# A change to a kernel

A Trainium2 kernel in raw Bass. Each change is traced through the code before it is run; then its result is given, and at the end why.

## The inputs

From the reference program:

~~~python
D_MODEL = 1024
BATCH = 1
SEQ = 256
DEPTH = 2
PLE_DIM = 256
EPS = 1e-6
N_ATTN_HEADS = 8
N_BUCKETS = 32
MAX_DISTANCE = 128
SC_WIDTH = D_MODEL // 2
CONV_WIDTH = 3
SWA_HEADS = N_ATTN_HEADS
SWA_KV_HEADS = 2
SWA_HEAD_DIM = (D_MODEL // 2) // SWA_HEADS
SWA_WINDOW = 128
SWA_BLOCK = 128
SWA_Q_WIDTH = SWA_HEADS * SWA_HEAD_DIM
SWA_KV_WIDTH = SWA_KV_HEADS * SWA_HEAD_DIM
D_IN_EVEN = 3 * SC_WIDTH + SWA_Q_WIDTH + 2 * SWA_KV_WIDTH
MOBA_HEADS = N_ATTN_HEADS
MOBA_HEAD_DIM = D_MODEL // MOBA_HEADS
MOBA_BLOCK = 256
MOBA_TOPK = 3
MOBA_Q_CHUNK = 32
D_FF = ((8 * D_MODEL // 3 + 127) // 128) * 128
N_EXPERTS = 8
TOP_K = 2
D_FF_EXPERT = 7 * D_MODEL // 2
N_EVEN = (DEPTH + 1) // 2
N_ODD = DEPTH // 2
kernel_name = "hybrid_conv_swa_moba_moe_trunk"
_drawn_inputs = setup_inputs
def setup_inputs(seed: int = 0) -> dict:
    key = jax.random.key(seed)
    ks = iter(jax.random.split(key, 40))
    f32 = jnp.float32
    def dense(shape, fan_in):
        return jax.random.normal(next(ks), shape, f32) * (fan_in ** -0.5)
    def gain(shape):
        return 1.0 + 0.05 * jax.random.normal(next(ks), shape, f32)
    return {
        "x": jax.random.normal(next(ks), (BATCH, SEQ, D_MODEL), f32),
        "p": jax.random.normal(next(ks), (DEPTH, BATCH, SEQ, PLE_DIM), f32),
        "rel_bias": 0.5 * jax.random.normal(next(ks), (N_BUCKETS, N_ATTN_HEADS), f32),
        "final_norm": gain((D_MODEL,)),
        "e_norm_mix": gain((N_EVEN, D_MODEL)),
        "e_w_in": dense((N_EVEN, D_MODEL, D_IN_EVEN), D_MODEL),
        "e_conv_w": dense((N_EVEN, CONV_WIDTH, SC_WIDTH), CONV_WIDTH),
        "e_sinks": 0.5 * jax.random.normal(next(ks), (N_EVEN, SWA_HEADS), f32),
        "e_w_out": dense((N_EVEN, SC_WIDTH + SWA_Q_WIDTH, D_MODEL), SC_WIDTH + SWA_Q_WIDTH),
        "e_norm_ffn": gain((N_EVEN, D_MODEL)),
        "e_ffn_gate": dense((N_EVEN, D_MODEL, D_FF), D_MODEL),
        "e_ffn_up": dense((N_EVEN, D_MODEL, D_FF), D_MODEL),
        "e_ffn_down": dense((N_EVEN, D_FF, D_MODEL), D_FF),
        "e_norm_ple": gain((N_EVEN, D_MODEL)),
        "e_ple_gate": dense((N_EVEN, D_MODEL, D_MODEL), D_MODEL),
        "e_ple_proj": dense((N_EVEN, PLE_DIM, D_MODEL), PLE_DIM),
        "o_norm_mix": gain((N_ODD, D_MODEL)),
        "o_w_qkv": dense((N_ODD, D_MODEL, 3 * D_MODEL), D_MODEL),
        "o_w_o": dense((N_ODD, D_MODEL, D_MODEL), D_MODEL),
        "o_norm_ffn": gain((N_ODD, D_MODEL)),
        "o_router": dense((N_ODD, D_MODEL, N_EXPERTS), D_MODEL),
        "o_exp_gate": dense((N_ODD, N_EXPERTS, D_MODEL, D_FF_EXPERT), D_MODEL),
        "o_exp_up": dense((N_ODD, N_EXPERTS, D_MODEL, D_FF_EXPERT), D_MODEL),
        "o_exp_down": dense((N_ODD, N_EXPERTS, D_FF_EXPERT, D_MODEL), D_FF_EXPERT),
        "o_norm_ple": gain((N_ODD, D_MODEL)),
        "o_ple_gate": dense((N_ODD, D_MODEL, D_MODEL), D_MODEL),
        "o_ple_proj": dense((N_ODD, PLE_DIM, D_MODEL), PLE_DIM),
    }
def setup_inputs(seed=0):
    import zlib
    import numpy as np
    out = dict(_drawn_inputs(seed))
    spreads = {}
    factors = {'e_sinks': 4.742, 'o_norm_ple': 66.872, 'e_norm_ple': 3.262, 'o_norm_mix': 2.96}
    for name, (base, spread) in spreads.items():
        noise = np.random.default_rng([zlib.crc32(name.encode()), seed]).standard_normal(out[name].shape)
        drawn = base * np.exp(spread * noise) if base else spread * noise
        out[name] = jnp.asarray(drawn.astype(out[name].dtype))
    for name, factor in factors.items():
        out[name] = (out[name] * factor).astype(out[name].dtype)
    return out
~~~

## The kernel

This version passes the check below. Parts that the changes do not touch are left out, as marked.

~~~python
from contextlib import ExitStack
import numpy as np
import concourse.bass as bass
from concourse import mybir
F32 = mybir.dt.float32
F32R = mybir.dt.float32r
I32 = mybir.dt.int32
U32 = mybir.dt.uint32
ALU = mybir.AluOpType
ACT = mybir.ActivationFunctionType
AX = mybir.AxisListType.X
P = 128
SEQ, D, HEADS, BUCKETS, PLE = 256, 1024, 8, 32, 256
TT = SEQ // P
KC = D // P
# ... lines 16 to 25 left out
EXPERTS, TOP_K, D_FFE = 8, 2, 3584
CUT = 7 * P
BLOCKS = D_FFE // CUT
PARTS = CUT // P
UP = 2 * CUT
# ... lines 31 to 39 left out
TILE = 2048
RAW, HI, LO = 6, 4, 3
# ... lines 42 to 81 left out
def trunk(nc, x, p, rel_bias, final_norm, e_norm_mix, e_w_in, e_conv_w, e_sinks, e_w_out,
# ... lines 83 to 90 left out
    with ExitStack() as ctx:
        def sb(name, shape, dt=F32):
            return ctx.enter_context(nc.sbuf_tensor(name, shape, dt))
        def sem(name):
            return ctx.enter_context(nc.semaphore(name))
# ... lines 96 to 100 left out
        x_hi = sb("x_hi", [P, KC, SEQ], F32R)
# ... lines 102 to 109 left out
        zeros_r = sb("zeros_r", [P, P], F32R)
# ... lines 111 to 180 left out
        R = lambda a, n: route[:, a:a + n]
# ... lines 182 to 191 left out
        before = cst[:, C_BEFORE:C_EIDX].rearrange("p (e f) -> p e f", e=E)
        eidx = cst[:, C_EIDX:C_STACK]
        count, over, orank, erank, room = R(116, 8), R(124, 8), R(132, 8), R(140, 8), R(148, 8)
# ... lines 195 to 218 left out
        bank = [banks[i // 2][:, i % 2 * HALF:(i % 2 + 1) * HALF] for i in range(8)]
# ... lines 220 to 225 left out
        hi_made, lo_made, tile_used = sem("hi_made"), sem("lo_made"), sem("tile_used")
# ... lines 227 to 260 left out
        hidT_ready, hidT_hi_made, hidT_lo_made = sem("hidT_ready"), sem("hidT_hi_made"), sem("hidT_lo_made")
        y_ready = sem("y_ready")
        y_made, scatter_ready = sem("y_made"), sem("scatter_ready")
# ... lines 264 to 269 stand in the diff
        ranked, pool_step, count_ready, xg_free = sem("ranked"), sem("pool_step"), sem("count_ready"), sem("xg_free")
        xg_scattered, xg_loaded = sem("xg_scattered"), sem("xg_loaded")
        y_stored, y_rows_stored, y_gathered = sem("y_stored"), sem("y_rows_stored"), sem("y_gathered")
# ... lines 273 to 281 left out
        def tile_at(i, j=None, b=None):
            n = MOE_T - SKIP + i
            if j is not None:
                n = n + DUO_TILES * j
            return n if b is None else n + STEP_TILES * b
# ... lines 287 to 292 stand in the diff
        def chunk_of(q):
            first = q // 2 * 2 * P
            return slice(first + q % 2, first + 2 * P, 2) if q < PARTS - 1 else slice(first, first + P)
        def step_no(j, b, more=1):
            return b + more if j is None else BLOCKS * j + b + more
# ... lines 298 to 314 left out
        def wait_sum(eng, done, b, n):
            eng.wait_ge(*((tile_used, n + 1) if b == 3 else (sum_ready, 3 * done + (b if done == 4 else BANKS.index(b)) + 1)))
        @block.sync
        def _(sp):
            def load(n, src, slot=None):
                if slot is not None or n >= RAW:
                    sp.wait_ge(lo_made, n - RAW + 1)
                slot = n % RAW if slot is None else slot
                sp.dma_start(raw[:, slot, 0:src.shape[1] * src.shape[2]].rearrange("p (c n) -> p c n", c=src.shape[1]), src)\
# ... lines 324 to 328 left out
            for t in range(TT):
                sp.dma_start(h[:, t], x[0, t * P:(t + 1) * P, :]).then_inc(x_loaded[t], 16)
# ... lines 331 to 364 left out
            eu = o_exp_up[0].rearrange("e (c p) (b n) -> e b p c n", p=P, n=CUT)
# ... lines 366 to 368 left out
            def up(w, e, of, k, i, j, b):
                load(tile_at(i, j, b), w[e, of, :, 2 * k:2 * k + 2], slot=(MOE_T - SKIP + i) % RAW)
            def down(e, of, k, i, j, b):
                load(tile_at(i, j, b), ed[e, of, k] if k < 3 else ed_last[e, of], slot=(MOE_T - SKIP + i) % RAW)
            def second_half(wide, small, of, j, b):
# ... lines 374 to 380 stand in the diff
                down(small_was, of_was, 0, 5, j, b)
                up(eu, wide, of, 1, 6, j, b)
                down(small_was, of_was, 1, 7, j, b)
                up(eu, wide, of, 2, 8, j, b)
                up(eu, wide, of, 3, 9, j, b)
                up(eg, small, of, 0, 10, j, b)
                up(eg, small, of, 1, 11, j, b)
                down(small_was, of_was, 2, 12, j, b)
# ... lines 389 to 401 stand in the diff
            for k in range(4):
                up(eu, 0, 0, k, 8 + k, None, None)
            sp.wait_ge(ids_ready, 1)
            first_small = sp.value_load(job_int[0:1, MOST:MOST + 1], min_val=0, max_val=EXPERTS - 1)
            for k in range(4):
                up(eg, first_small, 0, k, 12 + k, None, None)
            second_half(0, first_small, 0, None, None)
            last = last_duo(sp)
            with sp.Fori(0, last) as j:
                wide, small = wide_of(j), small_of(j)
                blocks(wide, small, j)
                sp.wait_ge(jobs_ready, 1)
# ... lines 414 to 420 stand in the diff
            for i in range(4):
                load(DUO_TILES * nj + (GATE1_T + i), rows_of(o_ple_gate[0], i), slot=(GATE1_T + i) % RAW)
            for b in range(4):
                t, half = b // 2, b % 2
                cols = slice(half * HALF, (half + 1) * HALF)
                sp.wait_ge(late_out if t else early_out, half + 1)
                sp.dma_start(out[0, t * P:(t + 1) * P, cols], xn[:, t, cols]).then_inc(out_stored, 16)
            sp.wait_ge(out_stored, 16 * 4)
        @block.gpsimd
        def _(pool):
# ... lines 431 to 463 left out
            def fill_slots():
# ... lines 465 to 472 left out
                for q, of in enumerate((pos1, gate)):
                    for t in range(TT):
                        ins = pool.tensor_tensor(terms[:, q, t], of_slot, of[:, t].unsqueeze(1).broadcast_to((P, slots, E)), ALU.mult)
# ... lines 476 to 510 left out
            def route_rows():
# ... lines 512 to 531 left out
                pool.wait_ge(y_stored, 32 * last + 32)
# ... lines 533 to 540 left out
                pool.wait_ge(fold_ready, BLOCKS * last + BLOCKS)
# ... lines 542 to 554 left out
        def _(act):
# ... lines 556 to 559 left out
            def split(n, at=None, rounds=None, size=TILE):
# ... lines 561 to 563 left out
                act.activation(w_hi[:, at % HI, 0:size], raw[:, at % RAW, 0:size], ACT.Copy).then_inc(hi_made, 1)
            def load_table(use, function):
                act.activation(table_probe[:, use:use + 1], cst[0:1, 0:1], function)
            def step(n, at=None, rounds=None):
                act.wait_ge(tile_used, n + 1)
                split(n + HI if at is None else None, None if at is None else at + HI, rounds)
# ... lines 570 to 606 left out
            def attention(layer, lead, extra, late=lambda hd: None):
                first = layer * HEADS
                def exponentials(hd):
                    a = first + hd
                    s, st = score[:, a % 2], stat[:, a % 2]
# ... lines 612 to 615 left out
                    act.activation(s[:, P:DIAGS], s[:, P:DIAGS], ACT.Exp, bias=st[:, 1, 1:2],
                                   accum_out=st[:, 2, 1:2]).then_inc(exp_made, 1)
# ... lines 618 to 651 left out
            act.wait_ge(tile_used, Q0_T + 2)
# ... lines 653 to 655 left out
            act.wait_ge(tile_used, KV_T + 1)
# ... lines 657 to 670 left out
            def conv_copy(n):
                act.wait_ge(tile_used, CONV_T + n + 1)
# ... lines 673 to 701 left out
            def ffn_block(b, n, cols=HALF, ups=2):
                count = TT * b
# ... lines 704 to 707 left out
                for t in range(TT):
                    if b:
                        act.wait_ge(hid_made, count)
# ... lines 711 to 779 left out
            act.dma_start(y_dram[(DUOS - 1) * P:MOST * P, :].rearrange("(j p) d -> p j d", p=P),
                          zero_rows.unsqueeze(1).broadcast_to((P, EXTRA + 1, D))).then_inc(y_stored, 16)
            act.dma_start(y_dram[SMALL_ROWS + (DUOS - 1) * SMALL:, :].rearrange("(j p) d -> p j d", p=SMALL),
                          zero_rows[0:SMALL].unsqueeze(1).broadcast_to((SMALL, EXTRA + 1, D))).then_inc(y_stored, 16)
# ... lines 784 to 790 left out
            def qkv_tile(i):
                act.wait_ge(tile_used, QKV_T + i + 1)
                if i == 2:
                    act.wait_ge(xg_zeroed, 16)
                    act.wait_ge(y_stored, 32)
# ... lines 796 to 803 left out
                split(QKV_T + i + HI)
            def beside1(hd):
                for i in qkv_beside(hd):
                    qkv_tile(i)
                if hd >= HEADS - 2:
                    step(OUT1_T + hd - HEADS + 2)
# ... lines 810 to 813 left out
            step(OUT1_T + 2)
# ... lines 815 to 824 left out
            step(OUT1_T + 3)
            load_table(3, ACT.Silu)
            def projected(b):
                act.wait_ge(*((tile_used, PROJ1_T + 1) if b == 3 else (proj_ready, b + 1)))
                act.activation(proj1[:, b], bank[b][:, :], ACT.Copy).then_inc(proj_made, 1)
            def gathered(half, j=None):
                act.wait_ge(gather_ready, half + 1 if j is None else 3 * j + (half + 1))
                src = bank[half + (4 if j is None else 0)]
                for k in range(4 * half, 4 * half + 4):
                    ins = act.activation(x_hi[:, k, 0:P], src[:, k % 4 * P:(k % 4 + 1) * P], ACT.Copy,
# ... lines 835 to 842 left out
            def used(i, j, b):
                act.wait_ge(tile_used, tile_at(i, j, b) + 1)
            def split_at(i, j, b, final=False):
                r = (MOE_T - SKIP + i) // RAW
                if j is not None:
                    r = r + (DUO_TILES // RAW) * j
                split(None, MOE_T - SKIP + i, r if b is None else r + (STEP_TILES // RAW) * b, size_of(i, b is None, final))
            def st(i, j, b, final=False):
                used(i, j, b)
                split_at(i + HI, j, b, final)
            def silu_wide(j, b):
                if b is not None or j is not None:
                    act.wait_ge(hidT_ready, step_no(j, b, 0))
                act.activation(in_halves(hid), gate_out, ACT.Silu).then_inc(e_silu_made, 1)
            def turned_wide(j, b):
                act.wait_ge(hidT_ready, 1 if b is None else step_no(j, b))
                act.activation(hidT_hi, turned.rearrange("p (c t) -> p c t", t=P), ACT.Copy).then_inc(hidT_hi_made, 1)
            def gate_copy():
                act.activation(in_halves(gate_s), gate_out, ACT.Copy).then_inc(s_copied, 1)
            def up_copy():
                act.activation(in_halves(up_s), up_out, ACT.Copy).then_inc(s_copied, 1)
            def silu_small(j, b):
                act.wait_ge(fold_ready, step_no(j, b, 0))
                act.activation(silu_s, gate_fold, ACT.Silu).then_inc(s_silu_made, 1)
            def high_small(j, b):
                act.wait_ge(s_hid_made, step_no(j, b, 0))
                act.activation(hid_two[:, :, 0:SMALL], hid_s.rearrange("p (c t) -> p c t", c=PARTS), ACT.Copy).then_inc(s_hi_made, 1)
            def y_wide(j, used_no):
# ... lines 871 to 878 stand in the diff
                    gathered(0, j + 1)
                if placing:
                    act.wait_ge(pickT_ready, 1)
                    act.activation(place, bank[0], ACT.Copy).then_inc(place_made, 1)
                st(18, j, b)
                if turn_next:
                    gathered(1, j + 1)
                st(19, j, b)
                st(20, j, b)
# ... lines 888 to 898 stand in the diff
                    act.wait_ge(y_stored, 32 * j + 32)
                    y_wide(j, tile_at(22, j, BLOCKS - 1))
                st(1, j, b)
                silu_small(j, b)
                st(2, j, b)
                high_small(j, b)
                st(3, j, b)
                silu_wide(j, b)
                if first:
                    act.wait_ge(y_made, 2 * j + 2)
                    act.dma_start(y_dram[bass.ds(j * P, P), :], y_sb).then_inc(y_stored, 16)
                st(4, j, b)
                st(5, j, b)
                if first:
                    gathered_small(j + 1)
                for i in range(6, 12):
# ... lines 915 to 927 stand in the diff
                silu_wide(None, None)
                st(8, None, None)
                st(9, None, None)
                gathered_small()
                for i in range(10, 14):
# ... lines 933 to 939 stand in the diff
            projected(1)
            gathered(1)
            step(PROJ1_T)
# ... lines 943 to 946 left out
            with act.Fori(0, last) as j:
                with act.Fori(1, BLOCKS - 1) as b:
                    block(b, j)
                block(BLOCKS - 1, j, turn_next=True)
                block(BLOCKS, j, first=True)
# ... lines 952 to 969 stand in the diff
            n = GATE1_T + DUO_TILES * nj
            norm(5, lambda: step(n - 1, GATE1_T - 1, (GATE1_T - 1 + HI) // RAW + (DUO_TILES // RAW) * nj))
# ... lines 972 to 974 left out
        def _(pe):
# ... lines 976 to 980 left out
            def w_tile(slot, n):
                return [w.rearrange("p (c n) -> p c n", n=n) for w in (w_hi[:, slot % HI], w_lo[:, slot % LO])]
            def both(pair, *at):
                return [t[at] for t in pair]
            XHL, MHL = (x_hi, x_lo), (m_hi, m_lo)
            ALL = slice(None)
            def wait_tile(n):
                pe.wait_ge(lo_made, n + 1)
# ... lines 989 to 992 left out
            def up_tile(n, b, slot=None, norm=None, between=None):
                wait_tile(n)
                w = w_tile(n if slot is None else slot, 2 * P)
                def part(f, ks, start):
                    for k in ks:
                        dst = bank[b][:, f * SEQ:(f + 1) * SEQ]
                        for i, (s, m) in enumerate(PASSES):
                            mm = pe.matmul(dst, both(w, ALL, k, slice(f * P, (f + 1) * P))[s], both(XHL, ALL, k)[m],
                                           start=start and (k, i) == (0, 0), stop=(k, i) == (KC - 1, 2), skip_group_check=True)
                    if (f, ks[-1]) == (1, KC - 1):
                        mm.then_inc(tile_used, 1)
# ... lines 1004 to 1009 left out
                def with_high(ks):
                    for k in ks:
                        pe.wait_ge(x_hi_made, KC * norm + k + 1)
                        for f in range(2):
                            for s in (1, 0):
                                pe.matmul(bank[b][:, f * SEQ:(f + 1) * SEQ], w[s][:, k, f * P:(f + 1) * P], x_hi[:, k],
                                          start=(k, f, s) == (0, 0, 1), stop=False, skip_group_check=True)
                def with_low(ks):
                    for k in ks:
                        wait_chunks(norm, k)
                        for f in range(2):
                            mm = pe.matmul(bank[b][:, f * SEQ:(f + 1) * SEQ], w[0][:, k, f * P:(f + 1) * P], x_lo[:, k],
                                           start=False, stop=k == KC - 1, skip_group_check=True)
# ... lines 1023 to 1027 left out
                with_low(range(KC // 2, KC)).then_inc(tile_used, 1)
# ... lines 1029 to 1035 left out
            def down_tile(n, a, c0, b0, start, stop, slot=None, last=False, chunks=(0, 1), before=None, banks=BANKS):
                wait_tile(n)
                w = w_tile(n if slot is None else slot, D)
                for pos, b in enumerate(banks):
# ... lines 1040 to 1042 left out
                    for kk in chunks:
                        three(bank[b0 + b][:, :], both(a, ALL, c0 + kk, slice(t * P, (t + 1) * P)),
                              both(w, ALL, kk, slice(half * HALF, (half + 1) * HALF)),
                              start and kk == 0, stop and kk == 1,
                              None if kk == 0 else tile_used if b == 3 else sum_ready if last else None)
# ... lines 1048 to 1126 left out
            for i in range(2):
# ... lines 1128 to 1142 left out
                mm.then_inc(tile_used, 1)
# ... lines 1144 to 1195 left out
            def gate_up_pair(n, first, ks, cols, norm=None):
                for part, c in enumerate(ks):
                    wait_tile(n + part)
                    w = w_tile(n + part, cols)
                    if norm is not None and part == 0:
# ... lines 1201 to 1213 left out
                        mm.then_inc(tile_used, 1)
# ... lines 1215 to 1229 left out
            def ffn_down(n, parity, c, first=False, last=False):
                wait_tile(n)
                w = w_tile(n, D)
                for b in BANKS:
# ... lines 1234 to 1239 left out
                    if b == 3:
                        mm.then_inc(tile_used, 1)
# ... lines 1242 to 1282 left out
            def gate(i, n, at):
# ... lines 1284 to 1289 left out
                hi, lo = w_tile(at, D)
# ... lines 1291 to 1305 left out
                mm.then_inc(tile_used, 1)
# ... lines 1307 to 1413 left out
            def turn_wide(j, b):
                pe.wait_ge(e_hid_made, 1 if b is None else step_no(j, b))
# ... lines 1416 to 1418 left out
            def fold_small(j, b):
                pe.wait_ge(s_copied, 2 * step_no(j, b, 0))
                for dst, src in ((gate_fold, gate_s), (up_fold, up_s)):
                    for q in range(PARTS):
                        mm = pe.matmul(dst[:, q * SMALL:(q + 1) * SMALL], src[:, chunk_of(q)], stacked[:, :], start=True, stop=True)
                mm.then_inc(fold_ready, 1)
            def up_tiles(i):
                at = MOE_T - SKIP + i
                return [w.rearrange("p (c n) -> p c n", n=CUT) for w in (w_hi[:, at % HI, 0:UP], w_lo[:, at % LO, 0:UP])]
            def wide_up(first, k, i, j, b, rows=None):
                hi, lo = up_tiles(i)
                def product(x, w, start=False, stop=False):
                    for kk in range(2):
                        for f in range(2):
                            mm = pe.matmul(bank[first + f][:, 0:CUT // 2], x[:, 2 * k + kk, 0:P], w[:, kk, f * (CUT // 2):(f + 1) * (CUT // 2)],
                                           start=start and kk == 0, stop=stop and kk == 1, skip_group_check=True)
                    return mm
                wait_high(tile_at(i, j, b))
                if rows is not None and k % 2 == 0:
                    pe.wait_ge(xg_hi_made, 3 * rows + (k // 2 + 1))
                product(x_hi, hi, start=k == 0)
                if rows is not None and k % 2 == 0:
                    pe.wait_ge(xg_lo_made, 3 * rows + (k // 2 + 1))
                product(x_lo, hi)
                wait_tile(tile_at(i, j, b))
                product(x_hi, lo, stop=k == 3).then_inc(tile_used, 1)
            def small_up(first, k, i, j, b):
                hi, lo = up_tiles(i)
                def product(w, start=False, stop=False):
                    for kk in range(2):
                        for f in range(2):
                            mm = pe.matmul(bank[first + f][:, 0:CUT // 2], x_two[:, 2 * k + kk, :], w[:, kk, f * (CUT // 2):(f + 1) * (CUT // 2)],
                                           start=start and kk == 0, stop=stop and kk == 1, skip_group_check=True)
                    return mm
                wait_high(tile_at(i, j, b))
# ... lines 1454 to 1472 stand in the diff
                    wait_tile(tile_at(i, j, b))
                    for half in range(2):
                        product(half, 1, 0)
                        product(half, 0, 1, end=True).then_inc(tile_used if half else y_ready, 1)
                    return
                for half in range(2):
                    product(half, 1, 0)
# ... lines 1480 to 1490 stand in the diff
                        mm = pe.matmul(bank[4 + half], hid_two[:, 2 * k + kk, :], w[m][:, kk, half * HALF:(half + 1) * HALF],
                                       start=False, stop=end, skip_group_check=True)
                    return mm
                if k == 0:
# ... lines 1495 to 1507 stand in the diff
                    turn_rows(j + 1)
                if placing:
                    pe.wait_ge(s_copied, 2 * step_no(j, b) - 1)
                    pe.wait_ge(pick_made, 4 * TT)
                    for q in range(2):
                        for t in range(TT):
                            mm = pe.transpose(bank[0][:, (2 * q + t) * P:(2 * q + t + 1) * P], pick_g[:, q, t], ident)
                    mm.then_inc(pickT_ready, 1)
                wide_down(1, 18, j, b)
# ... lines 1517 to 1529 stand in the diff
                wide_up(0, 0, 0, j, b)
                wide_up(0, 1, 1, j, b)
                fold_small(j, b)
                wide_up(0, 2, 2, j, b)
                wide_up(0, 3, 3, j, b)
                pe.wait_ge(s_hid_made, step_no(j, b, 0))
                wide_up(2, 0, 4, j, b)
# ... lines 1537 to 1542 stand in the diff
                wide_up(2, 1, 6, j, b)
                small_down(1, 7, j, b)
                wide_up(2, 2, 8, j, b)
                wide_up(2, 3, 9, j, b)
                pe.wait_ge(e_silu_made, step_no(j, b))
# ... lines 1548 to 1553 stand in the diff
                small_down(2, 12, j, b)
# ... lines 1555 to 1561 stand in the diff
            pe.wait_ge(proj_made, 2)
            for k in range(4):
                wide_up(0, k, 4 + k, None, None, rows=0)
            pe.wait_ge(proj_made, 4)
            for k in range(4):
                wide_up(2, k, 8 + k, None, None)
                if k == 1:
                    gather_small()
# ... lines 1570 to 1596 stand in the diff
        @block.vector
        def _(ve):
            steps = [0]
# ... lines 1600 to 1603 left out
            def split(n, at=None, size=TILE):
                at = n if at is None else at
                if at is not n or n >= LO:
                    ve.wait_ge(tile_used, n - LO + 1)
                ve.wait_ge(hi_made, n + 1)
                ve.tensor_tensor(w_lo[:, at % LO, 0:size], raw[:, at % RAW, 0:size], w_hi[:, at % HI, 0:size], ALU.subtract)\
# ... lines 1610 to 1628 left out
            def lows(i, halves=(0, 1), pairs=(0, 1)):
                for k in [4 * half + c for half in halves for c in range(2 * pairs[0], 2 * pairs[-1] + 2)]:
                    ve.wait_ge(x_hi_made, KC * i + k // 2 * 2 + 2)
                    if i == 4:
                        if k % 2 == 0:
                            ve.tensor_tensor(x_lo[:, k:k + 2, :], bank[TURN_BANKS[i][k // 2]][:, :].rearrange("p (k t) -> p k t", k=2),
                                             x_hi[:, k:k + 2, :], ALU.subtract).then_inc(x_lo_made, 2)
                        continue
                    src = bank[TURN_BANKS[i][k // 2]][:, (k % 2) * SEQ:(k % 2 + 1) * SEQ]
                    ve.scalar_tensor_tensor(out=x_lo[:, k, :], in0=src, scalar=gainT[:, k, i:i + 1], in1=x_hi[:, k, :],
# ... lines 1639 to 1677 left out
            def attention(layer, scale, lead, extra, early=lambda hd: None):
                first = layer * HEADS
                def maxima(hd):
                    a = first + hd
                    s, st = score[:, a % 2], stat[:, a % 2]
# ... lines 1683 to 1696 left out
                    else:
                        ve.tensor_scalar(st[:, 1, :], st[:, 0, :], -1.0, None, ALU.mult).then_inc(negmax_ready, 1)
# ... lines 1699 to 1704 left out
                def probabilities(hd):
                    a = first + hd
                    s, st = score[:, a % 2], stat[:, a % 2]
# ... lines 1708 to 1712 left out
                    ve.tensor_scalar(s[:, P:DIAGS], s[:, P:DIAGS], st[:, 4, 1:2], None, ALU.mult).then_inc(probs_ready, 1)
# ... lines 1714 to 1734 left out
            ve.memset(zeros_r[:, :].bitcast(F32), 0.0).then_inc(memsets_done, 1)
# ... lines 1736 to 1776 left out
            def conv_tile(n):
                i, part = n // 3, n % 3
                ve.wait_ge(tile_used, CONV_T + n + 1)
# ... lines 1780 to 1797 left out
            def conv_out(hd):
                if hd in (0, 3):
                    ve.wait_ge(tile_used, CONV_T + hd + 3)
# ... lines 1801 to 1812 left out
            def ffn_hidden(b, n, cols=HALF):
                ve.wait_ge(tile_used, n + 1)
# ... lines 1815 to 1879 left out
            def scale_k(i):
                pair, part = i // 3, i % 3
                if part == 0:
                    ve.wait_ge(tile_used, QKV_T + i + 1)
# ... lines 1884 to 1928 left out
            def rank_counts():
                ve.memset(job_int[:, :], 0)
                link(ve.memset(erank[:, 0:1], -1.0))
                mine = count[:, 1:].unsqueeze(2).broadcast_to((P, O, O))
                other = count[:, 1:].unsqueeze(1).broadcast_to((P, O, O))
# ... lines 1934 to 1948 left out
            def share_routes():
                link(ve.tensor_scalar(room, erank, WIDE_RANKS - 0.5, float(P - SMALL), ALU.is_lt, ALU.mult))
                link(ve.tensor_scalar(room, room, float(SMALL), None, ALU.add))
                link(ve.tensor_tensor(over, count, room, ALU.is_gt))
# ... lines 1953 to 1966 left out
            def gathered(half, j=None):
                ve.wait_ge(xg_hi_made, half + 1 if j is None else 3 * j + (half + 1))
                src = bank[half + (4 if j is None else 0)]
                for k in range(4 * half, 4 * half + 4):
                    ins = ve.scalar_tensor_tensor(out=x_lo[:, k, 0:P], in0=src[:, k % 4 * P:(k % 4 + 1) * P],
                                                  scalar=gainT[:, k, 4:5], in1=x_hi[:, k, 0:P], op0=ALU.mult, op1=ALU.subtract)
# ... lines 1973 to 1989 left out
            def lo(i, j=None, b=None, final=False):
                split(tile_at(i + LO, j, b), MOE_T - SKIP + i + LO, size_of(i + LO, b is None, final))
            def hidden_wide(j, b):
                ve.wait_ge(tile_used, tile_at(11 if b is None else 9, j, b) + 1)
                ve.wait_ge(e_silu_made, 1 if b is None else step_no(j, b))
                ve.tensor_tensor(in_halves(hid), in_halves(hid), up_out, ALU.mult).then_inc(e_hid_made, 1)
            def low_wide(j, b):
                ve.wait_ge(hidT_hi_made, 1 if b is None else step_no(j, b))
                ve.tensor_tensor(hidT_lo, turned.rearrange("p (c t) -> p c t", t=P), hidT_hi, ALU.subtract).then_inc(hidT_lo_made, 1)
            def hidden_small(j, b):
                ve.wait_ge(s_silu_made, step_no(j, b, 0))
                ve.tensor_tensor(hid_s, silu_s, up_fold, ALU.mult).then_inc(s_hid_made, 1)
            def low_small(j, b):
                ve.wait_ge(s_hi_made, step_no(j, b, 0))
                ve.tensor_tensor(hid_two[:, :, SMALL:P], hid_s.rearrange("p (c t) -> p c t", c=PARTS), hid_two[:, :, 0:SMALL], ALU.subtract)\
                    .then_inc(s_lo_made, 1)
            def fold_y(j):
                ve.wait_ge(y_stored, 32 * j + 48)
                for half in range(2):
# ... lines 2009 to 2014 stand in the diff
                hidden_small(j, b)
                lo(2, j, b)
                low_small(j, b)
                for i in range(3, 7):
                    lo(i, j, b)
# ... lines 2020 to 2023 left out
                lo(7, j, b)
                lo(8, j, b)
                hidden_wide(j, b)
                for i in range(9, 13):
# ... lines 2028 to 2046 stand in the diff
            gathered(0)
            gathered(1)
            split(OUT1_T + 3 + LO)
            rank_counts()
            split(PROJ1_T + LO)
            for i in range(4, 9):
                lo(i)
            gathered_small()
            lo(9)
            lo(10)
            hidden_wide(None, None)
            lo(11)
# ... lines 2059 to 2064 stand in the diff
            last = last_duo(ve)
            with ve.Fori(0, last) as j:
                block(1, j)
                block(2, j)
                block(3, j, turn_next=True)
                block(BLOCKS, j, first=True)
            ve.wait_ge(jobs_ready, 1)
            gated_picks(last)
# ... lines 2073 to 2080 stand in the diff
            scattered()
            lows(5)
            split(GATE1_T + LO - 1 + DUO_TILES * nj, GATE1_T + LO - 1)
# ... lines 2084 to 2103 left out
~~~

## The check

Each version is built for the chip and then run in the instruction-level simulator with its race detector on. The run must end, and the outputs must be finite and agree with the reference within bounds. A version can fail by a data race, a semaphore race, a deadlock, NaN or inf, wrong values, a read of memory that it has not written, or a refusal by the build. The simulator fills memory that was never written with NaN and refuses most reads of bytes that still belong to an earlier tile.

## Change 1, to the kernel above

~~~diff
--- before.py
+++ after.py
@@ -264,6 +264,7 @@
         s_copied, fold_ready, s_silu_made = sem("s_copied"), sem("fold_ready"), sem("s_silu_made")
         s_hid_made, s_hi_made, s_lo_made = sem("s_hid_made"), sem("s_hi_made"), sem("s_lo_made")
         y_under_made, y_folded = sem("y_under_made"), sem("y_folded")
+        small_cleared = sem("small_cleared")
         up_free = sem("up_free")
         ids_ready, stacked_made = sem("ids_ready"), sem("stacked_made")
         zero_rows_made, xg_zeroed, rows_made = sem("zero_rows_made"), sem("xg_zeroed"), sem("rows_made")
@@ -287,6 +288,8 @@
         def size_of(i, opening=False, final=False):
             if i >= STEP_TILES:
                 return TILE if final and i != STEP_TILES + 3 else TILE // 2 if final else UP
+            if final and i >= 16:
+                return UP if i < 20 else TILE if i < 23 else TILE // 2
             if i >= 16:
                 return UP if i % 2 else TILE if i < 22 else TILE // 2
             return UP if opening else {5: TILE, 7: TILE, 12: TILE, 14: TILE // 2}.get(i, UP)
@@ -374,7 +377,12 @@
                 for k in range(4):
                     down(wide, of, k, 16 + 2 * k, j, b)
                     up(eu, small, of, k, 17 + 2 * k, j, b)
-            def superstep(wide, of, small_was, of_was, small, j, b):
+            def final_half(wide, small, of, j, b):
+                for k in range(4):
+                    up(eu, small, of, k, 16 + k, j, b)
+                for k in range(4):
+                    down(wide, of, k, 20 + k, j, b)
+            def superstep(wide, of, small_was, of_was, small, j, b, half=second_half):
                 for k in range(4):
                     up(eg, wide, of, k, k, j, b)
                 up(eu, wide, of, 0, 4, j, b)
@@ -389,13 +397,13 @@
                 up(eg, small, of, 2, 13, j, b)
                 down(small_was, of_was, 3, 14, j, b)
                 up(eg, small, of, 3, 15, j, b)
-                second_half(wide, small, of, j, b)
+                half(wide, small, of, j, b)
             def wide_of(j):
                 return sp.value_load(job_int[0:1, bass.ds(j, 1)], min_val=0, max_val=EXPERTS - 1)
             def small_of(j):
                 return sp.value_load(job_int[0:1, bass.ds(j + MOST, 1)], min_val=0, max_val=EXPERTS - 1)
-            def blocks(wide, small, j):
-                with sp.Fori(1, BLOCKS) as b:
+            def blocks(wide, small, j, count=BLOCKS - 1):
+                with sp.Fori(1, count + 1) as b:
                     superstep(wide, b, small, b + (-1), small, j, b)
             for k in range(4):
                 up(eg, 0, 0, k, 4 + k, None, None)
@@ -414,7 +422,8 @@
                 wide, next_small = wide_of(j + 1), small_of(j + 1)
                 superstep(wide, 0, small, BLOCKS - 1, next_small, j, BLOCKS)
             wide, small = wide_of(last), small_of(last)
-            blocks(wide, small, last)
+            blocks(wide, small, last, BLOCKS - 2)
+            superstep(wide, BLOCKS - 1, small, BLOCKS - 2, small, last, BLOCKS - 1, final_half)
             for k in range(4):
                 down(small, BLOCKS - 1, k, k, last, BLOCKS)
             nj = last + 1
@@ -871,8 +880,10 @@
                 for half in range(2):
                     act.wait_ge(*((tile_used, used_no + 1) if half else (y_ready, j + 1)))
                     act.activation(y_sb[:, half * HALF:(half + 1) * HALF], bank[6 + half], ACT.Copy).then_inc(y_made, 1)
-            def second_half(j, b, turn_next=False, first=False, placing=False, final=False):
+            def second_half(j, b, turn_next=False, first=False, placing=False):
+                used(15, j, b)
                 gate_copy()
+                split_at(15 + HI, j, b)
                 st(16, j, b)
                 st(17, j, b)
                 if turn_next:
@@ -888,11 +899,28 @@
                 if first:
                     act.wait_ge(y_folded, 2 * j + 2)
                     act.dma_start(y_dram[bass.ds(j * SMALL + SMALL_ROWS, SMALL), :], y_sb[0:SMALL]).then_inc(y_stored, 16)
-                st(21, j, b, final)
-                st(22, j, b, final)
+                st(21, j, b)
                 used(23, j, b)
                 up_copy()
-                split_at(23 + HI, j, b, final)
+                split_at(22 + HI, j, b)
+                split_at(23 + HI, j, b)
+            def final_half(j, b):
+                used(15, j, b)
+                gate_copy()
+                split_at(15 + HI, j, b, True)
+                for i in range(16, 19):
+                    st(i, j, b, True)
+                used(19, j, b)
+                up_copy()
+                split_at(19 + HI, j, b, True)
+                st(20, j, b, True)
+                silu_small(j, b + 1)
+                st(21, j, b, True)
+                high_small(j, b + 1)
+                st(22, j, b, True)
+                act.wait_ge(y_stored, 32 * j + 32)
+                y_wide(j, tile_at(23, j, b))
+                split_at(23 + HI, j, b, True)
             def block(b, j, turn_next=False, first=False, placing=False, final=False):
                 st(0, j, b)
                 if first:
@@ -915,13 +943,15 @@
                     st(i, j, b)
                 turned_wide(j, b)
                 for i in range(12, 15):
-                    st(i, j, b)
+                    st(i, j, b, final)
                 if first:
                     for half in range(2):
                         act.activation(y_under[:, half * HALF:(half + 1) * HALF], bank[4 + half][SMALL:P, :], ACT.Copy)\
                             .then_inc(y_under_made, 1)
-                st(15, j, b)
-                second_half(j, b, turn_next, first, placing, final)
+                if final:
+                    final_half(j, b)
+                else:
+                    second_half(j, b, turn_next, first, placing)
             def opening():
                 for i in range(4, 8):
                     st(i, None, None)
@@ -933,7 +963,6 @@
                     st(i, None, None)
                 turned_wide(None, None)
                 st(14, None, None)
-                st(15, None, None)
                 second_half(None, None)
             gathered(0)
             projected(0)
@@ -952,18 +981,14 @@
             block(1, last, placing=True)
             block(2, last)
             block(3, last, final=True)
-            act.wait_ge(y_stored, 32 * last + 32)
-            y_wide(last, tile_at(22, last, BLOCKS - 1))
-            silu_small(last, BLOCKS)
-            high_small(last, BLOCKS)
             used(0, last, BLOCKS)
             split_at(STEP_TILES + 3 + 1, last, BLOCKS - 1, True)
             used(1, last, BLOCKS)
             split_at(STEP_TILES + 4 + 1, last, BLOCKS - 1, True)
             used(2, last, BLOCKS)
             split_at(STEP_TILES + 5 + 1, last, BLOCKS - 1, True)
-            used(3, last, BLOCKS)
             for half in range(2):
+                act.wait_ge(*((tile_used, tile_at(3, last, BLOCKS) + 1) if half else (y_ready, last + 2)))
                 act.activation(y_sb[:, half * HALF:(half + 1) * HALF], bank[4 + half], ACT.Copy).then_inc(y_made, 1)
             nj = last + 1
             load_table(4, ACT.Sigmoid)
@@ -1454,19 +1479,19 @@
                 product(hi, start=k == 0)
                 wait_tile(tile_at(i, j, b))
                 product(lo, stop=k == 3).then_inc(tile_used, 1)
-            def wide_down(k, i, j, b, start=False, stop=False):
+            def wide_down(k, i, j, b, stop=False):
                 w = w_tile(MOE_T - SKIP + i, D)
                 made = 1 if b is None else step_no(j, b)
-                def product(half, s, m, first=False, end=False):
+                def product(half, s, m, end=False):
                     for kk in range(2 if k < 3 else 1):
                         mm = pe.matmul(bank[6 + half], (hidT_hi, hidT_lo)[s][:, 2 * k + kk, :], w[m][:, kk, half * HALF:(half + 1) * HALF],
-                                       start=first and kk == 0, stop=end, skip_group_check=True)
+                                       start=False, stop=end, skip_group_check=True)
                     return mm
                 if k == 0:
                     pe.wait_ge(hidT_hi_made, made)
                 wait_high(tile_at(i, j, b))
                 for half in range(2):
-                    product(half, 0, 0, first=start and k == 0)
+                    product(half, 0, 0)
                 if k == 0:
                     pe.wait_ge(hidT_lo_made, made)
                 if k == 3 and stop:
@@ -1480,11 +1505,11 @@
                 wait_tile(tile_at(i, j, b))
                 product(0, 0, 1)
                 product(1, 0, 1).then_inc(tile_used, 1)
-            def clear_small():
+            def clear_wide():
                 for half in range(2):
-                    pe.matmul(bank[4 + half], zeros_r[:, :], x_hi[:, 0:2, :].rearrange("p k t -> p (k t)"), start=True, stop=False,
+                    pe.matmul(bank[6 + half], zeros_r[:, :], x_hi[:, 0:2, :].rearrange("p k t -> p (k t)"), start=True, stop=False,
                               skip_group_check=True)
-            def small_down(k, i, j, b, stop=False):
+            def small_down(k, i, j, b, stop=False, last=False):
                 w = w_tile(MOE_T - SKIP + i, D)
                 def product(half, m, end=False):
                     for kk in range(2 if k < 3 else 1):
@@ -1495,13 +1520,19 @@
                     pe.wait_ge(s_hi_made, step_no(j, b, 0))
                     pe.wait_ge(s_lo_made, step_no(j, b, 0))
                 wait_high(tile_at(i, j, b))
+                if last:
+                    wait_tile(tile_at(i, j, b))
+                    for half in range(2):
+                        product(half, 0)
+                        product(half, 1, end=True).then_inc(tile_used if half else y_ready, 1)
+                    return
                 for half in range(2):
                     product(half, 0)
                 wait_tile(tile_at(i, j, b))
                 product(0, 1, end=stop and k == 3)
                 product(1, 1, end=stop and k == 3).then_inc(tile_used, 1)
-            def second_half(j, b, turn_next=False, first=False, placing=False, stop=False):
-                wide_down(0, 16, j, b, start=first or b is None)
+            def second_half(j, b, turn_next=False, placing=False):
+                wide_down(0, 16, j, b)
                 small_up(2, 0, 17, j, b)
                 if turn_next:
                     pe.wait_ge(s_copied, 2 * step_no(j, b) - 1)
@@ -1517,13 +1548,16 @@
                 small_up(2, 1, 19, j, b)
                 wide_down(2, 20, j, b)
                 small_up(2, 2, 21, j, b)
-                wide_down(3, 22, j, b, stop=stop)
-                if first:
-                    pe.wait_ge(y_folded, 2 * j + 2)
-                if first or b is None:
-                    clear_small()
+                wide_down(3, 22, j, b, stop=turn_next)
                 small_up(2, 3, 23, j, b)
-            def step(b, j, turn_next=False, first=False, placing=False, stop=False):
+            def final_half(j, b):
+                for k in range(4):
+                    small_up(2, k, 16 + k, j, b)
+                wide_down(0, 20, j, b)
+                fold_small(j, b + 1)
+                for k in range(1, 4):
+                    wide_down(k, 20 + k, j, b, stop=k == 3)
+            def first_half(b, j, first=False):
                 pe.wait_ge(s_copied, 2 * step_no(j, b, 0) - 1)
                 if first:
                     pe.wait_ge(xg_lo_made, 3 * j + 5)
@@ -1537,6 +1571,7 @@
                 if first:
                     pe.wait_ge(y_made, 2 * j + 2)
                     pe.wait_ge(xg_loaded, 32 * j + 32)
+                pe.wait_ge(small_cleared, 2 * j + 2)
                 small_down(0, 5, j, b)
                 if first:
                     turn_small()
@@ -1548,6 +1583,7 @@
                 if first:
                     pe.wait_ge(xg_hi_made, 3 * j + 6)
                     pe.wait_ge(xg_lo_made, 3 * j + 6)
+                    clear_wide()
                 small_up(0, 0, 10, j, b)
                 small_up(0, 1, 11, j, b)
                 turn_wide(j, b)
@@ -1555,7 +1591,6 @@
                 small_up(0, 2, 13, j, b)
                 small_down(3, 14, j, b, stop=first)
                 small_up(0, 3, 15, j, b)
-                second_half(j, b, turn_next, first, placing, stop)
             proj(1, (0, 1))
             gather_first()
             proj(1, (2, 3))
@@ -1570,27 +1605,30 @@
             pe.wait_ge(e_silu_made, 1)
             pe.wait_ge(xg_hi_made, 3)
             pe.wait_ge(xg_lo_made, 3)
+            clear_wide()
             small_up(0, 0, 12, None, None)
             small_up(0, 1, 13, None, None)
             turn_wide(None, None)
             small_up(0, 2, 14, None, None)
             small_up(0, 3, 15, None, None)
-            second_half(None, None)
             last = last_duo(pe)
             pe.wait_ge(stacked_made, 1)
             with pe.Fori(0, last) as j:
-                with pe.Fori(1, BLOCKS - 1) as b:
-                    step(b, j)
-                step(3, j, turn_next=True, stop=True)
-                step(BLOCKS, j, first=True)
-            step(1, last, placing=True)
-            step(2, last)
+                with pe.Fori(1, BLOCKS) as b:
+                    second_half(j, b + (-1))
+                    first_half(b, j)
+                second_half(j, BLOCKS - 1, turn_next=True)
+                first_half(BLOCKS, j, first=True)
+            for b in range(1, BLOCKS):
+                second_half(last, b - 1, placing=b == 2)
+                first_half(b, last)
+            final_half(last, BLOCKS - 1)
+            small_down(0, 0, last, BLOCKS)
+            small_down(1, 1, last, BLOCKS)
             pe.wait_ge(place_made, 1)
-            step(3, last, stop=True)
-            fold_small(last, BLOCKS)
             scatter_wide(last)
-            for k in range(4):
-                small_down(k, k, last, BLOCKS, stop=True)
+            small_down(2, 2, last, BLOCKS)
+            small_down(3, 3, last, BLOCKS, last=True)
             scatter_small(last)
             nj = last + 1
             gate(5, GATE1_T + DUO_TILES * nj, GATE1_T)
@@ -2009,6 +2047,9 @@
                     cols = slice(half * HALF, (half + 1) * HALF)
                     ve.wait_ge(y_under_made, 2 * j + (half + 1))
                     ve.tensor_tensor(y_sb[0:SMALL, cols], bank[4 + half][0:SMALL, :], y_under[:, cols], ALU.add).then_inc(y_folded, 1)
+                for half in range(2):
+                    ve.wait_ge(y_folded, 2 * j + (half + 1))
+                    ve.memset(bank[4 + half], 0.0).then_inc(small_cleared, 1)
             def block(b, j, turn_next=False, first=False, adding=None, final=False):
                 lo(0, j, b)
                 lo(1, j, b)
@@ -2028,19 +2069,23 @@
                     lo(i, j, b)
                 low_wide(j, b)
                 for i in range(13, 18):
-                    lo(i, j, b)
+                    lo(i, j, b, final)
                 if first:
                     fold_y(j)
                 if adding is not None:
                     add_rows(*divmod(adding + 1, 2))
-                lo(18, j, b)
+                lo(18, j, b, final)
                 if turn_next:
                     gathered(0, j + 1)
-                lo(19, j, b)
+                lo(19, j, b, final)
                 if turn_next:
                     gathered(1, j + 1)
-                lo(20, j, b)
+                lo(20, j, b, final)
+                if final:
+                    hidden_small(j, b + 1)
                 lo(21, j, b, final)
+                if final:
+                    low_small(j, b + 1)
                 lo(22, j, b, final)
                 lo(23, j, b, final)
             split(OUT1_T + 2 + LO)
@@ -2059,6 +2104,8 @@
             share_routes()
             lo(12)
             lo(13)
+            for half in range(2):
+                ve.memset(bank[4 + half], 0.0).then_inc(small_cleared, 1)
             low_wide(None, None)
             for i in range(14, 24):
                 lo(i)
@@ -2073,8 +2120,6 @@
             block(1, last)
             block(2, last, adding=0)
             block(3, last, adding=2, final=True)
-            hidden_small(last, BLOCKS)
-            low_small(last, BLOCKS)
             for i in range(STEP_TILES, STEP_TILES + 3):
                 lo(i, last, BLOCKS - 1, True)
             nj = last + 1
~~~

### Trace

1. Hunks in order.
- New semaphore `small_cleared`.
- `size_of`: with `final`, tiles 16-19 are UP, 20-22 TILE, 23 half a TILE.
- sync: `final_half` loads four up tiles (16-19), then four down tiles (20-23). `blocks` takes a count, and the last superstep uses `final_half`.
- act: `second_half` does `used(15)`, `gate_copy`, then the split. `up_copy` now precedes the split of tile 22+HI. There is a new `final_half`, and the tail is rearranged.
- pe: `wide_down` loses its start flag. `clear_small` (banks 4, 5) becomes `clear_wide` (banks 6, 7). `small_down` gains `last`. `second_half` moves out of the step. There is a new `final_half`, and `place_made` is waited later.
- vector: memsets of banks 4, 5 with `small_cleared` in `fold_y` and the opening. `hidden_small`/`low_small` move into the final block.

2. Tile numbering. Does `second_half(j, b + (-1))` name the same tiles as before? BLOCKS = 3584/896 = 4 and a step has 24 tiles (0-23), so DUO_TILES needs to be 96 for (j, 0) to match (j-1, 4). `step_no(j, b)` gives 4j+b+1: at j=0, b=0 it is 1, which is the opening's value, and at j=1, b=0 it is 5, the value of (0, 4). The definition of DUO_TILES is left out. The loops of act and vector still run 1..4 in the same order, so the split of the PE step alters only where the loop is cut. Final sizes agree too: sync loads up tiles at 16-19 and down tiles at 20-23, and `size_of` gives UP, TILE and TILE//2 (the single-chunk last down).

3. `small_cleared`. The opening memsets give 2. `fold_y(j)` adds 2 after every duo, so 2j+4 holds before duo j+1. PE waits `2 * j + 2` before each `small_down(0, 5, ...)`: for j=0, 2; for j=1, 4; for `last`, 2*last+2. In `fold_y` the memset of a half waits `y_folded` at 2j+half+1, and that add waited `y_under_made`, so ACT's copy of the upper partitions and the vector read of the lower ones are both finished. Act's `y_under` copy comes after `used(14)`, the end of tile 14, the last small product. The counts close.

4. Accumulating without `start` after a memset. The Trainium skill gives memset to 0.0 with no `first_mm` as a valid idiom on trn2: the product either adds to zero or overwrites. `small_down` covers 128 partitions and both 512-column halves, and the memset covers the whole banks. In the opening, banks 4 and 5 were read by `gathered`, which vector finished earlier after waiting `xg_hi_made`. Values hold.

5. `clear_wide`. Zeros times `x_hi` with `start=True` writes all 512 columns and 128 partitions of banks 6 and 7. In `first_half(first=True)` it follows `wait_ge(y_made, 2 * j + 2)` (ACT has copied out the old sums) and both third-count `xg_*_made` waits. The opening waits on `xg_hi_made` 3 and `xg_lo_made` 3. Later `wide_down` products add. This closes.

6. `final_half` on PE. Before, the second half began with `wide_down(0, 16, ...)`, whose k == 0 waits are `hidT_hi_made` and `hidT_lo_made`, and only then came `small_up(2, 0, 17, ...)`. Now four `small_up(2, k, 16 + k)` come first. Who still reads banks 2 and 3 at that point?

The location of `turned` is on a left-out line but can be derived. It holds 7*128 = 896 fp32 columns, so two banks. When `turn_wide` runs, banks 0 and 1 hold the open group of `small_up(0, 0..1)`, banks 4 and 5 the small sums, and banks 6 and 7 the wide sums from earlier blocks. Only banks 2 and 3 are free, since `up_out` was consumed by `hidden_wide` before `e_hid_made`. PSUM has eight banks, so `turned` lies in banks 2 and 3.

7. Is vector's read of `turned` ordered before the first `small_up(2, 0, 16)` product? The reader is `low_wide`: `ve.tensor_tensor(hidT_lo, turned..., hidT_hi, ALU.subtract).then_inc(hidT_lo_made, 1)`. Take relative tile numbers in the last block 3. Vector order: `lo(9)`..`lo(12)` make low tiles 12-15 (LO = 3), then `low_wide`, then `lo(13)` makes low tile 16.

PE order after `turn_wide`: `small_down(2, 12)`, `small_up(0, 2, 13)`, `small_down(3, 14)`, `small_up(0, 3, 15)`. These need low tiles up to 15 only, all made before `low_wide`. Next, `small_up(2, 0, 16)` does `wait_high(tile 16)` and then `product(hi, start=True)`. Only after that does `wait_tile` ask for low tile 16.

8. Could `wait_high` carry the order? Its body is left out; by its name and the printed use it waits for the high part, `hi_made`. High tile 16 is made by act's `st(12)`, which follows `turned_wide` on ACT. So ACT's own read of `turned` is ordered. `st(12)` waits `tile_used` for tile 12 and has no printed wait on `hidT_lo_made`. Vector's read depends on `hidT_hi_made`, but nothing printed makes PE or ACT wait for that read. The raw load of tile 16 waits only for `lo_made` 16-6+1 = 11. `wait_tile` for 16 would order it, since `lo(13)` comes after `low_wide` on vector, but it stands behind the start product.

The first PE wait on `hidT_lo_made` is in `wide_down(0, 20)`, four tiles too late. So a PE write with `start=True` into banks 2 and 3 and a vector read of the same columns are unordered. The Trainium skill also says a TensorE write and a VectorE read of one bank and quadrant collide in hardware.

9. Other places in the ending. `fold_small(last, BLOCKS)` waits `s_copied` 2*(4*last+4), covered by `gate_copy` and by `up_copy` after `used(19)`. `silu_small` on act follows `st(20)`, and PE issues the fold after tile 20, so there is no cycle. Vector's `hidden_small` after `lo(20)` waits for it, and `high_small` comes after `st(21)`. `lo(20)` precedes them and supplies tile 23. Then `y_wide` waits `y_ready` last+1 and tile 23.

The tail `small_down(..., last=True)` adds one to `y_ready`, giving the last+2 that act waits for, and `tile_used` for tile 3 covers the second half. `place_made` is awaited before `scatter_wide`, the likely user of `place`. No deadlock appears.

10. Weighing. Counts, sizes and values hold. One fault stands: in `final_half`, the opening product of `small_up(2, 0, 16)` overwrites banks 2 and 3 with no wait for `low_wide`, because the wait moved with `wide_down(0)`. The missing edge exists on every schedule, so a race detector should report it. The forecast is a data race in PSUM. What remains open about this fault is the placement of `turned` and the body of `wait_high`, the first derived by exclusion and the second read from its name.

Verdict before the run: it fails with a data race (chance of passing: 6 in 100).

### Result

The version failed with a data race.

~~~text
PsumBankConflict: PSUM bank conflict (core 0): PE WRITE(banks1) and the earlier DVE READ(banks1) both use PSUM bank 2, partitions 0-31, and nothing orders them: the earlier instruction is DVE instruction #948 and engine PE is only synchronized with DVE instructions through #947.
Prior Instruction I-10755 : DVE TensorTensor wait:S[hidT_hi_made]>=R[DVE_tmp_10730] out=[dt.float32r@m_lo_set:[[2048, 128], [1, 896]]] in=[dt.float32@banks1_set:[[1024, 128], [1, 896]], dt.float32r@m_hi_set:[[2048, 128], [1, 896]]] op=AluOpType.subtract  update:S[hidT_lo_made]++1
Current Instruction I-8486 :  PE Matmult wait:S[hi_made]>=R[PE_tmp_8483] out=[dt.float32@banks1_set:[[1024, 128], [1, 448]]] in=[dt.float32r@w_hi_set:[[8192, 128], [1, 448]], dt.float32r@x_hi_set+128:[[2048, 128], [1, 128]]] start_tensor_calc=True stop_tensor_calc=False tile_size=(128, 128) tile_position=(0, 0) 
~~~

## Trying a fix

Steps 6 to 8 found it. DVE #948 is `low_wide`, reading `turned` (banks1, 896 columns) and raising `hidT_lo_made`; PE's I-8486 is `final_half`'s first `small_up` product, waiting on `hi_made`. PE, synchronized through #947, needs that semaphore before tile 16.

~~~diff
--- before.py
+++ after.py
@@ -1552,4 +1552,5 @@
                 small_up(2, 3, 23, j, b)
             def final_half(j, b):
+                pe.wait_ge(hidT_lo_made, step_no(j, b))
                 for k in range(4):
                     small_up(2, k, 16 + k, j, b)
~~~

`low_wide` adds one to `hidT_lo_made` per step, so `step_no(j, b)` counts exactly this read. It needs only `turned_wide` and the low tiles through 15, all of which precede PE's new wait, so no cycle forms. The later equal wait in `wide_down` is already met. The remaining risk is a second fault in the rearranged tail, in the left-out scatter lines or in buffers that may be aliased; the printed counts there close. Chance of passing: 85 in 100.

The patched version passed the check.

The patched version passed, which bears out the missing wait and the check found no second fault in the rearranged tail; it was not run on a chip. The patch cures the fault and keeps the regrouped tiles. The only overlap it removes is the racing one: even the first high product of tile 16 now waits for `low_wide`. The equal wait inside `wide_down(0, 20, j, b)` is redundant there but harmless, and no other printed place needs mending.

## Why change 1 failed

The rule is that a TensorE write, with `start=True` or without, may go into a bank and quadrant only when it is ordered after every earlier read there by another engine. `wide_down(0, 16, ...)` came first before the change, and its k == 0 branch supplied that order for vector's read, as it still does in `second_half`.

A chip would be exposed too (not run): the Trainium skill's PSUM page says a TensorE write meeting a VectorE read in one bank and quadrant raises `PSUM_COLLISION` and mostly returns wrong data.

The trace in hindsight. The forecast before the first run was right, and steps 7 and 8 decided it. Step 6 placed `turned` by exclusion, its definition being left out; the message confirms the placement. Step 8 read `wait_high` from its name; the message confirms the wait on `hi_made`. Step 2 left DUO_TILES open; the pass of the patched version shows that the renumbering holds in the simulator.

Step 3 is loose: "the end of tile 14, the last small product" holds for the small down sums only, as `small_up(0, 3, 15, j, b)` follows.

To carry over. When a reorder moves a call whose first branch holds a wait, check whether the calls now ahead of it write memory (here PSUM banks) that another engine's access, formerly covered by that wait, may still be using.
